# A change to a kernel

A Trainium2 kernel in Tile. Each change is traced through the code before it is run; then its result is given, and at the end why.

## The inputs

From the reference program:

~~~python
D_MODEL = 1024
BATCH = 1
SEQ = 256
DEPTH = 2
CTX_LEN = 256
GRID_W = 64
FOURIER_WIDTH = D_MODEL // 4
FOURIER_GROUPS = 4
FOURIER_GROUP_DIM = FOURIER_WIDTH // FOURIER_GROUPS
POOL_WINDOWS = (2, 4, 8, 16)
POOL_WIDTH = D_MODEL // 4
POOL_GROUP_DIM = POOL_WIDTH // len(POOL_WINDOWS)
HEAD_DIM = 64
Q_WIDTH = D_MODEL // 2
N_HEADS = Q_WIDTH // HEAD_DIM
N_KV_HEADS = N_HEADS // 4
GQA_GROUP = N_HEADS // N_KV_HEADS
KV_WIDTH = N_KV_HEADS * HEAD_DIM
ROPE_THETA = 10000.0
ROPE_AX_FREQS = HEAD_DIM // 4
Q_BLOCK = 128
N_BRANCHES = 3
OFF_P = FOURIER_WIDTH
OFF_Q = OFF_P + POOL_WIDTH
OFF_K = OFF_Q + Q_WIDTH
OFF_V = OFF_K + KV_WIDTH
OFF_G = OFF_V + KV_WIDTH
IN_COLS = OFF_G + N_BRANCHES * D_MODEL
PEER_HEADS = 8
PEER_KEYS = 128
PEER_EXPERTS = PEER_KEYS * PEER_KEYS
PEER_TOPK = 16
PEER_KEY_DIM = 128
PEER_QDIM = 2 * PEER_KEY_DIM
PEER_CHUNK = 128
EPS = 1e-6
MIX_WIDTH = 2 * D_MODEL
BLOCK = 128
SWA_HEADS = (MIX_WIDTH // 4) // HEAD_DIM
SWA_WINDOW = 128
def setup_inputs(seed=0):
    out = dict(first_inputs(seed))
    for name, value in second_inputs(seed + 1).items():
        if name != "x":
            out[name + "_2"] = value
    return out
def setup_inputs(seed=0):
    import zlib
    import numpy as np
    out = dict(_drawn_inputs(seed))
    spreads = {}
    factors = {'ctx': 2.732,
     'norm_mix': 4.743,
     'pool_scale': 6.209,
     'q_norm': 8.0,
     'k_norm': 8.0,
     'norm_ffn': 3.415,
     'swa_sinks_2': 8.0,
     'ssm_norm_w_2': 3.658,
     'norm_xq_w_2': 8.0,
     'norm_mem_w_2': 8.0}
    for name, (base, spread) in spreads.items():
        noise = np.random.default_rng([zlib.crc32(name.encode()), seed]).standard_normal(out[name].shape)
        drawn = base * np.exp(spread * noise) if base else spread * noise
        out[name] = jnp.asarray(drawn.astype(out[name].dtype))
    for name, factor in factors.items():
        out[name] = (out[name] * factor).astype(out[name].dtype)
    return out
~~~

## The kernel

This version passes the check below. Parts that the changes do not touch are left out, as marked.

~~~python
from contextlib import ExitStack
import numpy as np
import concourse.bass as bass
import concourse.tile as tile
from concourse import mybir
from concourse.masks import make_identity
F32 = mybir.dt.float32
FR = mybir.dt.float32r
BF = mybir.dt.bfloat16
I32 = mybir.dt.int32
U32 = mybir.dt.uint32
AF = mybir.ActivationFunctionType
OP = mybir.AluOpType
AX = mybir.AxisListType
D = 1024
L = 256
EPS = 1e-6
# ... lines 18 to 23 stand in the diff
KV1 = 16 - sum(NG[1:])
K_ = [KV1 + sum(NG[1:n]) for n in range(1, 7)]
# ... lines 26 to 32 stand in the diff
    return ap.to_broadcast(shape)
def r3(ap, a):
    return ap.rearrange("p (a b) -> p a b", a=a)
class Net:
    def __init__(self, tc, ins, outs, dbg=None):
        self.tc, self.nc, self.i, self.o = tc, tc.nc, ins, outs
        self.dbg = dbg or {}
        self.es = ExitStack()
        self.rr = 0
# ... lines 42 to 47 stand in the diff
    def setup(self):
        nc, es, i = self.nc, self.es, self.i
        c = self.cst = self.pool(es, "cst")
        self.wp = self.pool(es, "wp")
        self.sm = self.pool(es, "sm", bufs=4)
        self.ps = self.pool(es, "ps", space=bass.MemoryType.PSUM)
        self.dr = self.pool(es, "dr", space=bass.MemoryType.DRAM)
        self.ident = c.tile([128, 128], F32, name="ident")
        make_identity(nc, self.ident)
        self.identb = c.tile([128, 128], BF, name="identb")
        nc.vector.tensor_copy(self.identb, self.ident)
        self.eps = c.tile([128, 1], F32, name="eps")
        nc.vector.memset(self.eps, EPS)
        self.x = c.tile([128, 2, D], F32, name="x")
        self.xt = [self.x[:, t] for t in range(2)]
# ... lines 63 to 68 left out
    def weave(units, fill=iter(()), per=1, width=3):
        units, live = list(units), []
        while units or live:
            new = []
            if units and len(live) < width:
                u = units.pop(0)
# ... lines 75 to 87 left out
    def split(self, src, hi, lo, scale=None):
        nc = self.nc
        if scale is None:
            nc.scalar.copy(hi, src)
            nc.vector.tensor_sub(lo, src, hi.bitcast(F32))
        else:
            nc.scalar.activation(hi, src, AF.Copy, scale=scale)
            nc.vector.scalar_tensor_tensor(lo, src, scale, hi.bitcast(F32), op0=OP.mult, op1=OP.subtract)
# ... lines 96 to 99 left out
    def plan(self):
        i = self.i
        for l in range(2):
# ... lines 103 to 108 left out
            yield "mix", l, p
            p = [i["wq"][l, m] for m in range(16)] + [i["peer_uT"][l, c] for c in range(WHOLE[l], AHEAD[l])]
            for c in range(128):
                p += [i["peer_uT"][l, c]] if c >= AHEAD[l] else []
                p += [i["peer_v2"][l, c - LAG]] if c >= LAG else []
            p += [i["peer_v2"][l, c] for c in range(128 - LAG, 128)]
            yield "peer", l, p
        for l in range(2):
# ... lines 117 to 120 left out
            yield "hybrid", l, p
            yield "memory", l, [i["w_mq"][l, m] for m in range(8)] + [i["w_mo"][l, n, j] for j in range(4) for n in range(2)]
    def fetch(self):
        while self.todo and len(self.ready) < WB:
            src = self.todo.pop(0)
# ... lines 126 to 132 left out
            self.ready.append((src, hi, lo))
    def wload(self, ap, k):
        self.fetch()
        src, hi, lo = self.ready.pop(0)
        assert src.tensor.name == ap.tensor.name and src.offset == ap.offset, (src, ap)
        return r3(hi, k), r3(lo, k)
    def mm3(self, ps, a, b, start, stop):
        (ah, al), (bh, bl) = a, b
        mm = self.nc.tensor.matmul
        mm(ps, ah, bh, start=start, stop=False)
        mm(ps, ah, bl, start=False, stop=False)
        self.last = mm(ps, al, bh, start=False, stop=stop).ins
    def proj_T(self, ps, hT, src, t0=0, w=256):
        wh, wl = self.wload(src, 8)
        s = slice(t0, t0 + w)
        for k in range(8):
            self.mm3(ps, (wh[:, k], wl[:, k]), (hT[0][:, k, s], hT[1][:, k, s]), k == 0, k == 7)
    def proj_tok(self, *args, **kw):
        for _ in self.proj_tok_steps(*args, **kw):
            pass
    def proj_tok_steps(self, pss, hT, srcs, w=512, tiles=None, js=None, start=True, stop=True):
        nk = 1024 // w
        for j, src in enumerate(srcs):
            wh, wl = self.wload(src, nk)
            for n, t in enumerate(tiles or range(len(pss))):
                s = slice(t * 128, t * 128 + 128)
                for k in range(nk):
                    kk = (js[j] if js else j) * nk + k
# ... lines 161 to 188 stand in the diff
            self.nc.vector.tensor_scalar(dg, self.ident, rs[:, t:t + 1], None, op0=OP.mult)
            dgs.append(dg)
        return dgs
    def normed_T(self, tiles, hi, lo, pool, scale, shift=None, full=None, dgs=None):
        nc = self.nc
        n = len(tiles)
        dgs = dgs or self.norm_diag(tiles, pool)
        for k in range(8):
            ps = self.psum()
            for t, y in enumerate(tiles):
                nc.tensor.matmul(ps[:, t * 128:(t + 1) * 128], y[:, k * 128:(k + 1) * 128], dgs[t], start=True, stop=True)
            if lo is None:
                nc.scalar.activation(hi[0][:, k], ps[:, :n * 128], AF.Copy, scale=scale(k, 0))
                nc.vector.tensor_scalar(hi[1][:, k], ps[:, :n * 128], scale(k, 1), None, op0=OP.mult)
                continue
            if shift is None:
                self.split(ps[:, :n * 128], hi[:, k], lo[:, k], scale(k, 0))
                continue
            h = pool.tile([128, 512], F32, tag="hrow", name="hrow", bufs=2) if full is None else full[:, k]
            for t in range(0, n, 2):
                s = slice(t * 128, (t + 2) * 128)
                nc.scalar.activation(h[:, s], ps[:, s], AF.Identity, bias=shift(k, t), scale=scale(k, t))
            nc.vector.tensor_copy(hi[:, k], h[:, :n * 128])
            nc.vector.tensor_sub(lo[:, k], h[:, :n * 128], hi[:, k].bitcast(F32))
    def rowvec(self, pool, name, n, l):
        t = pool.tile([128, n], F32, name="rv_" + name)
        ap = self.i[name]
        self.nc.sync.dma_start(t, bass.AP(tensor=ap.tensor, offset=ap.offset + l * n, ap=[[0, 128], [1, n]]))
        return t
    def mem_h(self, p, np_):
# ... lines 219 to 223 left out
        mem = p.tile([128, 2, D], F32, name="memx")
# ... lines 225 to 228 left out
    def mem_kv(self, l, steps, p=None):
        nc, i, mm = self.nc, self.i, self.nc.tensor.matmul
        if p:
            h = p.tile([128, 8, 256], F32, tag="mnT", name="mnT", bufs=1)
            nc.gpsimd.dma_start(h.rearrange("p a b -> p (a b)"), self.memd[l])
            hT = [h[:, k] for k in range(8)]
        else:
            hT = self.gap.pop(0)
        for s in steps:
            w = r3(self.gap.pop(0) if not p and s == steps[0] else self.mem_w(l, s), 8)
            pt = self.psum(True)[:, :256]
            for t in range(s // 8 + 1):
                for k in range(8):
                    if s < 8:
                        mm(pt, w[:, k], hT[k], start=k == 0, stop=k == 7)
                    else:
                        mm(pt[:, t * 128:t * 128 + 128], hT[k][:, t * 128:t * 128 + 128], w[:, k], start=k == 0, stop=k == 7)
            if p:
                o = p.tile([128, 256], F32, tag="mo", name="mo", bufs=2)
            else:
                o = self.wp.tile([128, 1024], F32, tag="raw", name="raw", bufs=RB)[:, :256]
            nc.scalar.copy(o, pt)
            if s < 8:
                nc.gpsimd.dma_start(self.kvd[l][0, :, s * 256:s * 256 + 256], o)
            else:
                nc.gpsimd.dma_start(r3(self.kvd[l][1], 2)[:, :, s * 128 - 1024:s * 128 - 896], r3(o, 2))
    def mem_w(self, l, s):
        return self.wraw(self.i["w_mv" if s > 7 else "w_mk"][l, s % 8])
    def gap_load(self, key):
        l, steps = GAPS[key]
        h = [r3(self.wraw(self.memd[l, :, n * 1024:n * 1024 + 1024]), 4) for n in range(2)]
        self.gap += [[a[:, k] for a in h for k in range(4)], self.mem_w(l, steps[0])]
    def gap_fill(self, *key):
        if key in GAPS:
            with self.tc.issue_after(self.last):
                self.mem_kv(*GAPS[key])
    def first_setup(self, es):
        nc, i = self.nc, self.i
        p = self.f1 = self.pool(es, "f1")
        self.ctx = p.tile([128, 2, D], F32, name="ctx")
# ... lines 269 to 273 left out
        self.xt += [self.ctx[:, t] for t in range(2)]
# ... lines 275 to 297 left out
    def bcast_col(self, out, modT, ch, stream, pool, f=1.0):
        nc = self.nc
        m = modT[:, ch, :, stream]
        if f != 1.0:
            m = pool.tile([128, 8], F32, tag="mf", name="mf", bufs=2)
            nc.vector.tensor_scalar(m, modT[:, ch, :, stream], f, None, op0=OP.mult)
# ... lines 304 to 309 left out
    def mod_scale(self, modT, ch, gname, l, pool):
# ... lines 311 to 314 left out
        for k in (slice(0, 4), slice(4, 8)):
            nc.vector.tensor_scalar(sc[:, k], modT[:, ch, k], 1.0, None, op0=OP.add)
            nc.vector.tensor_tensor(sc[:, k], sc[:, k], bc(gT[:, k, None], [128, 4, 2]), op=OP.mult)
        return sc
    def headnorm(self, ps, nh, pool):
# ... lines 320 to 322 left out
        nc.scalar.activation(sq[:, :w], ps, AF.Square)
        ss = self.sm.tile([128, 8], F32, tag="hs", name="hs")
        nc.vector.tensor_reduce(ss[:, :nh], r3(sq[:, :w], nh), AX.X, OP.add)
        sd = self.sm.tile([128, 8], F32, tag="hd", name="hd")
        nc.scalar.activation(sd[:, :nh], ss[:, :nh], AF.Sqrt, bias=self.eps, scale=1.0 / 64)
        rs = self.sm.tile([128, 8], F32, tag="hr", name="hr")
        nc.vector.reciprocal(rs[:, :nh], sd[:, :nh])
        qn = pool.tile([128, 512], F32, tag="qn", name="qn", bufs=1)
        nc.vector.tensor_tensor(r3(qn[:, :w], nh), r3(ps, nh), bc(rs[:, :nh, None], [128, nh, 64]), op=OP.mult)
        return qn[:, :w]
    def rope(self, out, src, cos, sin, nh, nb, f, pool):
# ... lines 334 to 339 left out
        for j in range(2):
            for b in range(nb):
                nc.vector.tensor_tensor(t5[:, :, b, j], s5[:, :, b, 1 - j], bc(n4[:, None, b, j], [128, nh, f]), op=OP.mult)
        nc.vector.tensor_tensor(r3(out, nh), r3(src, nh), bc(cos[:, None, :], [128, nh, 64]), op=OP.mult)
        nc.vector.tensor_add(out, out, t[:, :w])
    def rope_tables1(self, l, p, rope1):
# ... lines 346 to 348 left out
        nc.sync.dma_start(g, bass.AP(tensor=q.tensor, offset=q.offset + l * 128, ap=[[0, 128], [64, 2], [1, 64]]))
# ... lines 350 to 374 left out
    def softmax_row(self, tp, ps, scale, bufs):
        nc = self.nc
        mx = self.sm.tile([128, 1], F32, tag="mx", name="mx")
        sm = self.sm.tile([128, 1], F32, tag="smm", name="smm")
        nc.vector.tensor_reduce(mx, ps, AX.X, OP.max)
        nc.vector.tensor_scalar(mx, mx, -scale, None, op0=OP.mult)
        p = tp.tile([128, 512], F32, tag="p", name="p", bufs=bufs)[:, :ps.shape[1]]
        nc.scalar.activation(p, ps, AF.Exp, bias=mx, scale=scale, accum_out=sm)
        nc.vector.reciprocal(sm, sm)
        nc.scalar.activation(p, p, AF.Copy, scale=sm)
        return p
    def mix(self, l, both):
        nc, i = self.nc, self.i
        T, TB = 512, 512 if both else 256
        nt = TB // 128
        with ExitStack() as es:
            modT = self.modT = self.ada[l][1]
            ap = self.pool(es, f"mix{l}")
# ... lines 393 to 405 left out
            kp = self.pool(ek, f"mixk{l}", side="right")
# ... lines 407 to 417 left out
            with ExitStack() as en:
                mp = self.pool(en, "mkh", side="right") if l == 0 else None
                self.gap_fill("mix", l)
                np_ = self.pool(en, f"nrm{l}", side="right")
                self.normed_T(self.xt, hT[0], hT[1], np_, lambda k, t: sc[:, k, t // 2:t // 2 + 1],
                              lambda k, t: modT[:, 0, k, t // 2:t // 2 + 1])
                pss = self.banks(nt)
                self.proj_tok(pss, hT, [i["w_fp"][l, j] for j in range(4)])
                if l == 0:
                    self.mem_h(mp, np_)
            with ExitStack() as ea:
                tp = self.pool(ea, f"mixa{l}", side="right")
                f = tp.tile([128, nt, 512], F32, name="fp")
                rope = self.rope_tables1(l, tp, rope1)
                for t in range(nt):
                    self.evac(f[:, t], pss[t])
# ... lines 434 to 446 left out
            if l == 0:
                self.ada.append(self.ada_start(1))
                mp = self.pool(es, "adaw", side="right")
                more = (self.ada_part(self.ada[n // 12], [n % 12], mp) for n in range(6, 12 + ADA))
            gp = self.pool(es, f"mixg{l}", side="right")
            acc = gp.tile([128, 8, TB], F32, name="macc")
            with ExitStack() as ea:
                tp = self.pool(ea, f"mixt{l}", side="right")
                gates = self.gates_fp(l, tp, hT, frT, plT, acc, TB, more)
# ... lines 456 to 460 left out
            tp = self.pool(es, f"mixc{l}", side="right")
            m2 = [tp.tile([128, D], F32, name=f"m2_{s}") for s in range(nt // 2)]
# ... lines 463 to 465 left out
            for m in range(8):
                pg, py = self.psum(m % 2), self.psum(m % 2)
                self.proj_T(pg[:, :TB], hT, i["w_g"][l, 2, m], 0, TB)
                if m % 2 == 0:
                    wb = self.wload(i["w_ao"][l, m // 2], 8)
                for j in range(4):
                    k = (m % 2) * 4 + j
                    self.mm3(py[:, :TB], (wb[0][:, k], wb[1][:, k]), (oT[0][:, j], oT[1][:, j]), j == 0, j == 3)
                next(more, 0)
                sig = self.gate(tp, pg, py, TB)
                nc.vector.tensor_add(sig, sig, acc[:, m])
                self.split(sig, mT[0][:, m], mT[1][:, m])
            for n in range(2):
                pss = self.banks(nt)
                self.proj_tok(pss, mT, [i["w_out"][l, n, j] for j in range(4)])
                c = slice(n * 512, n * 512 + 512)
                for t in range(nt):
# ... lines 483 to 488 stand in the diff
        sig = tp.tile([128, 512], F32, tag="sig", name="sig", bufs=2)[:, :TB]
        self.nc.scalar.activation(sig, pg[:, :TB], AF.Tanh, scale=0.5)
        out = sig if out is None else out
        self.nc.vector.scalar_tensor_tensor(out, sig, 1.0, py[:, :TB], op0=OP.add, op1=OP.mult)
        return out
    def gates_fp(self, l, tp, hT, frT, plT, acc, TB, more):
        nc, i = self.nc, self.i
        for m in range(8):
            wb = self.wload(i["w_fpo"][l, m], 4)
            for g, src in enumerate((frT, plT)):
                pg, py = self.psum(True), self.psum(True)
                self.proj_T(pg[:, :TB], hT, i["w_g"][l, g, m], 0, TB)
                for j in range(2):
                    k = g * 2 + j
                    self.mm3(py[:, :TB], (wb[0][:, k, :128], wb[1][:, k, :128]), (src[0][:, j], src[1][:, j]), j == 0, j == 1)
                next(more, 0)
                sig = self.gate(tp, pg, py, TB, acc[:, m] if g == 0 else None)
                if g:
                    nc.vector.tensor_add(acc[:, m], acc[:, m], sig)
                yield True
    def qk_unit(self, tp, rope, ps, t, gi, out, v):
# ... lines 510 to 512 left out
        s = slice(t * 128, t * 128 + 128)
# ... lines 514 to 517 left out
        else:
            nc.vector.tensor_tensor(r3(r, nh), r3(q, nh), bc(kg[:, gi, None, :], [128, nh, 64]), op=OP.mult)
# ... lines 520 to 529 left out
    def attn1_unit(self, tp, qT, kT, v, oT, st, j, qt):
# ... lines 531 to 553 left out
        s = slice(q0, q0 + 128)
        self.split(po[:, :128], oT[0][:, j, s], oT[1][:, j, s])
    def fourier(self, tp, f, st, ch, frT, cseq, cch):
        nc = self.nc
        s = slice(st * 256, st * 256 + 256)
# ... lines 559 to 570 left out
    def pool_branch(self, tp, f, st, ch, pw, pscale, plT, band):
        nc = self.nc
        s = slice(st * 256, st * 256 + 256)
# ... lines 574 to 585 left out
    def peer(self, l, both):
        nc, i = self.nc, self.i
        NT = 4 if both else 2
        nd = 3 if both else 2
        T, TD = NT * 128, nd * 128
        xt, modT = self.xt, self.modT
        with ExitStack() as es:
            pa = self.pool(es, f"pa{l}")
            lp = self.pool(es, f"lp{l}")
# ... lines 595 to 601 left out
            mp = self.pool(em, "mkv") if both else None
            vp = self.pool(er, "vp", side="right")
            v16 = [vp.tile([128, 16, 16], F32, name=f"v16_{t}") for t in range(NT)]
            i16 = [vp.tile([128, 16, 16], U32, name=f"i16_{t}") for t in range(NT)]
            self.gap_fill("peer", l)
            with ExitStack() as e2:
                np_ = self.pool(e2, "nrm2", side="right")
                self.normed_T(xt[:NT], hT[0], hT[1], np_, lambda k, t: sc[:, k, t // 2:t // 2 + 1],
                              lambda k, t: modT[:, 3, k, t // 2:t // 2 + 1], h32)
            top = [vp.tile([128, 8, 16], F32, name=f"top{t}") for t in range(NT)]
            pos = [vp.tile([128, 8, 16], U32, name=f"pos{t}") for t in range(NT)]
            with ExitStack() as e2:
                np_ = self.pool(e2, "wqp", side="right")
                scs, made = {}, []
                for cg in range(5):
                    qT = np_.tile([128, 4, 512], F32, tag="pq", name="pq", bufs=2) if cg < 4 else None
                    for c in range(4 if cg < 4 else 1):
# ... lines 619 to 622 left out
                        if c == 0 and cg:
                            for t in range(NT):
# ... lines 625 to 632 left out
                        keys = np_.tile([128, 4, 128], F32, tag="keys", name="keys", bufs=2)
                        nc.gpsimd.dma_start(keys, i["keysT"][l, cg])
                    if cg:
                        for t in range(NT):
                            sc = scs[cg - 1, t]
                            for c in range(4):
                                n = (cg - 1) * 4 + c
                                self.top16(np_, sc[:, c * 128:c * 128 + 128], v16[t][:, n], i16[t][:, n], "tk")
                            self.candidates(np_, v16[t], top[t], pos[t], cg - 1)
            with ExitStack() as e2:
                rp = self.pool(e2, "rt", side="right")
                self.iota128 = rp.tile([128, 128], F32, name="iota128")
                nc.sync.dma_start(self.iota128, i["iota128"])
                self.iota8 = rp.tile([128, 128, 8], BF, name="iota8")
                nc.vector.tensor_copy(self.iota8, bc(self.iota128[:, :, None], [128, 128, 8]))
                if both:
                    self.mem_kv(0, range(NG[0], 16), mp)
                for t in range(NT):
                    self.soft(rp, top[t])
                for t in range(NT):
                    self.route(rp, top[t], pos[t], i16[t], t, l, wd if t < nd else None, idx, gg)
            er.close()
            if both:
                self.mem_kv(1, range(KV1), mp)
            ahead = AHEAD[l]
            gs = [self.expert_in(lp, l, c, hT, h32, TD, c < WHOLE[l]) for c in range(ahead)]
            em.close()
            acc = [[self.psum(t == 2 and n) for n in range(2)] for t in range(nd)]
            gp = self.pool(es, f"gp{l}", side="right")
            gat = self.gathered(gp, hT, idx, gg, TD) if nd < NT else None
            nb = TD // 16
            ready = {}
            done = 0
            for c in range(128):
# ... lines 667 to 669 left out
                                              wd[:, :, c * 16:c * 16 + 128].rearrange("b p x -> p b x"))
                g = gs[c] if c < ahead else self.expert_in(lp, l, c, hT, h32, TD, False)
                a = gp.tile([128, TD], F32, tag="A", name="A", bufs=2)
                mul = nc.vector.tensor_tensor(r3(a, nb), r3(g, nb), win[:, :, c % 8], op=OP.mult)
                ah = gp.tile([128, TD], FR, tag="Ah", name="Ah", bufs=LAG + 1)
                al = gp.tile([128, TD], FR, tag="Al", name="Al", bufs=LAG + 1)
                self.split(a, ah, al)
                ready[c] = ah, al
                while gat and done < max(c - 11, 0) * 128 // 116:
                    done += 1
                    with self.tc.issue_after(dma.ins), self.tc.issue_after(mul.ins):
                        next(gat)
                if c == 122:
# ... lines 683 to 696 stand in the diff
                        o = gp.tile([128, D], F32, tag="gat", name="gat", bufs=5)[:, :512]
                        nc.vector.tensor_mul(o, m5[t // 2][:, d], acc[t][n])
                    else:
# ... lines 700 to 705 stand in the diff
        ps = self.psum(True)
        if whole:
            u = r3(self.wraw(self.i["peer_uT"][l, c]), 8)
            for k in range(8):
                self.nc.tensor.matmul(ps[:, :TD], u[:, k], h32[:, k], start=k == 0, stop=k == 7)
        else:
            u = self.wload(self.i["peer_uT"][l, c], 8)
            for k in range(8):
                self.mm3(ps[:, :TD], (u[0][:, k], u[1][:, k]), (hT[0][:, k, :TD], hT[1][:, k, :TD]), k == 0, k == 7)
        g = lp.tile([128, TD], F32, tag="G", name="G", bufs=15 if TD > 256 else 36)
        self.nc.scalar.activation(g, ps[:, :TD], AF.Gelu_apprx_tanh)
        return g
    def gathered(self, gp, hT, idx, gg, t0):
        nc, i = self.nc, self.i
        h2 = gp.tile([128, D], F32, tag="h2", name="h2", bufs=1)
# ... lines 721 to 729 left out
        acc = self.gacc = gp.tile([128, D], F32, tag="gacc", name="gacc", bufs=1)
        for n in range(256):
            s = n % 128
            u = gp.tile([128, D], F32, tag="gat", name="gat", bufs=5)
            nc.gpsimd.indirect_dma_start(out=u, out_offset=None, in_=i["peer_u" if n < 128 else "peer_v"],
                                         in_offset=bass.IndirectOffsetOnAxis(ap=idx[:, s:s + 1], axis=0))
            if n < 128:
                nc.vector.scalar_tensor_tensor(u, u, 1.0, h2, op0=OP.mult, op1=OP.mult, accum_out=a[:, s:s + 1])
            elif s == 0:
                nc.vector.tensor_scalar(acc, u, ga[:, 0:1], None, op0=OP.mult)
            else:
                nc.vector.scalar_tensor_tensor(acc, u, ga[:, s:s + 1], acc, op0=OP.mult, op1=OP.add)
# ... lines 742 to 765 left out
    def soft(self, rp, top):
# ... lines 767 to 773 left out
        V.tensor_tensor(top, top, bc(gs[:, :, None], [128, 8, 16]), op=OP.mult)
    def route(self, rp, top, pos, i16, t, l, wd, idx, gg):
# ... lines 776 to 779 left out
        for n, (op, x) in enumerate(((OP.logical_shift_right, 4), (OP.logical_shift_right, 2), (OP.bitwise_and, 12),
# ... lines 781 to 786 left out
        V.scalar_tensor_tensor(pf[:, 2], pf[:, 0], 3.5, pf[:, 2], op0=OP.is_lt, op1=OP.mult)
# ... lines 788 to 791 left out
        for a in range(2):
            for j in range(16):
                pr = rp.tile([128, 8, 16], BF, tag="pr", name="pr", bufs=6)
                V.scalar_tensor_tensor(pr, r3(ab[:, a], 8), float(j), bc(ib[:, :, a, j, None], [128, 8, 16]), op0=OP.is_equal, op1=OP.mult)
                pr = pr.rearrange("p h s -> p (h s)")
                o = ps[:, a * 128:a * 128 + 128]
                if wd is None:
# ... lines 799 to 802 left out
        if wd is None:
            ef = rp.tile([128, 2, 128], F32, tag="ef", name="ef")
            nc.scalar.copy(ef, r3(ps[:, :256], 2))
            V.scalar_tensor_tensor(ef[:, 0], ef[:, 0], 128.0, ef[:, 1], op0=OP.mult, op1=OP.add)
# ... lines 807 to 817 left out
        for b in range(8):
            wb = rp.tile([128, 128, 16], F32, tag="wb", name="wb", bufs=2)
            for q in range(4):
# ... lines 821 to 829 left out
                for j in range(4):
                    jj = q % 2 * 4 + j
                    if jj % 3 == 1:
                        V.tensor_scalar(og[:, j], o2[:, :, jj], eT[:, 1, t0 + j:t0 + j + 1], None, op0=OP.mult)
                    else:
                        nc.scalar.activation(og[:, j], o2[:, :, jj], AF.Copy, scale=eT[:, 1, t0 + j:t0 + j + 1])
# ... lines 836 to 838 left out
    def second_setup(self, es):
        nc, i = self.nc, self.i
        p = self.s1 = self.pool(es, "s1")
# ... lines 842 to 849 left out
    def softplus(self, out, x, p, sign):
# ... lines 851 to 854 left out
        nc.scalar.activation(e, e, AF.Exp, scale=-1.0)
# ... lines 856 to 859 left out
        nc.vector.tensor_scalar(r, z2, 2.0 / 17, 2.0 / 15, op0=OP.mult, op1=OP.add)
# ... lines 861 to 864 left out
        nc.vector.tensor_scalar(e, x, float(sign), 0.0, op0=OP.mult, op1=OP.max)
        nc.vector.tensor_add(out, r, e)
    def normT(self, hT, wname, l, p):
        with ExitStack() as en:
            np_ = self.pool(en, "nrm", side="right")
            g = p.tile([128, 8], F32, tag="gT", name="gT")
            self.nc.sync.dma_start(g, self.i[wname][l])
            self.normed_T(self.xt[:2], hT[0], hT[1], np_, lambda k, t: g[:, k:k + 1])
    def pair_unit(self, tp, j, qT, kT_of, v_of, fox, c4, gT, yT, y0):
        nc = self.nc
        ps = [self.psum() for _ in range(2)]
        mx, nm, sm = (self.sm.tile([128, 2, 2], F32, tag="b" + n, name="b" + n) for n in ("mx", "nm", "sm"))
        for n, qt in enumerate((1, 0)):
            nk = (qt + 1) * 128
            for a in range(2):
# ... lines 880 to 882 left out
                if fox is not None:
# ... lines 884 to 888 left out
                if fox is None and qt == 1:
# ... lines 890 to 893 left out
        if fox is None:
            nc.vector.scalar_tensor_tensor(mx, mx, 0.125, c, op0=OP.mult, op1=OP.max)
            nc.vector.tensor_scalar(nm, mx, -1.0, None, op0=OP.mult)
# ... lines 897 to 900 left out
        for n, nk in enumerate((256, 128)):
            p = tp.tile([128, 2, nk], F32, tag=f"bp{n}", name="bp", bufs=2)
            for a in range(2):
                nc.scalar.activation(p[:, a], ps[n][:, a * nk:(a + 1) * nk], AF.Exp, bias=nm[:, n, a:a + 1],
                                     scale=0.125 if fox is None else 1.0, accum_out=sm[:, n, a:a + 1])
            P.append(p)
        if fox is None:
            es = self.sm.tile([128, 2, 2], F32, tag="bes", name="bes")
            nc.vector.tensor_add(es, c, nm)
            nc.scalar.activation(es, es, AF.Exp)
            nc.vector.tensor_add(sm, sm, es)
        nc.vector.reciprocal(sm, sm)
        for n, p in enumerate(P):
            nc.vector.tensor_tensor(p, p, bc(sm[:, n, :, None], list(p.shape)), op=OP.mult)
        yield True
        pTs = []
        for a in range(2):
            pt = self.psum()
            for m, (n, kb) in enumerate(((1, 0), (0, 0), (0, 1))):
# ... lines 920 to 932 left out
    def conv_unit(self, l, cp, hT, cw, m, xs, bcT):
# ... lines 934 to 939 left out
        acc = cp.tile([128, 256], F32, tag="cacc", name="cacc", bufs=3)
        nc.scalar.activation(acc, ps, AF.Identity, bias=cw[:, m, 4:5], scale=cw[:, m, 3:4])
        for w in range(3):
            nc.vector.scalar_tensor_tensor(acc, u[:, w:w + 256], cw[:, m, w:w + 1], acc, op0=OP.mult, op1=OP.add)
        if m >= 8:
            self.silu = nc.scalar.activation(bcT[:, m - 8], acc, AF.Silu).ins
            return
        self.silu = nc.scalar.activation(acc, acc, AF.Silu).ins
        yield True
        pt = self.psum()
        for t in range(2):
            nc.tensor.transpose(pt[:, t * 128:t * 128 + 128], acc[:, t * 128:t * 128 + 128], self.ident)
        self.evac(xs[:, :, m * 128:m * 128 + 128], r3(pt[:, :256], 2))
    def rope_unit(self, pp, ps, t, gi, out, va):
# ... lines 954 to 956 left out
        s = slice(t * 128, t * 128 + 128)
# ... lines 958 to 971 left out
    def hybrid(self, l):
        nc, i = self.nc, self.i
        with ExitStack() as es:
            ap = self.pool(es, f"hyb{l}")
# ... lines 976 to 978 left out
            sz = bp.tile([128, 2, D], F32, name="sz")
# ... lines 980 to 989 left out
            xs = bp.tile([128, 2, D], F32, name="xs")
# ... lines 991 to 996 left out
            al = self.rowvec(bp, "a_log_2", 16, l)
# ... lines 998 to 1005 left out
            with ExitStack() as ec:
                self.gap_fill("hybrid", l)
                self.normT(hT, "nm2T", l, bp)
                pp = self.pool(ec, f"hyp{l}", side="right")
# ... lines 1010 to 1015 left out
                for k in range(8):
                    c = slice(k * 24, k * 24 + 24)
                    self.mm3(ps[:24, :256], (wf[0][:, c], wf[1][:, c]), (hT[0][:, k], hT[1][:, k]), k == 0, k == 7)
# ... lines 1019 to 1027 left out
                with self.tc.issue_after(self.silu):
                    self.softplus(nlf, fd[:, :, 0:8], pp, -1.0)
                    self.softplus(dt, fd[:, :, 8:24], pp, 1.0)
                    nc.scalar.activation(al, al, AF.Exp)
# ... lines 1032 to 1037 left out
            at = self.pool(eb, f"hyt{l}", side="right")
            ssd = self.ssd_units(l, at, dt, al, dsk, xs, bcT)
# ... lines 1040 to 1048 left out
            pso = [[self.psum(True) for _ in range(2)], [self.psum() for _ in range(2)]]
            out = self.hybrid_out(l, pso, yT)
# ... lines 1051 to 1063 left out
    def hybrid_fill(self, l, hT, sz, qbT, kbT, vb):
        nc, i = self.nc, self.i
        for n in range(2):
            pss = [self.psum(True) for _ in range(2)]
            for _ in self.proj_tok_steps(pss, hT, [i["w2z"][l, n, j] for j in range(4)]):
                yield True
            for t in range(2):
                z = sz[:, t, n * 512:n * 512 + 512]
                nc.scalar.activation(z, pss[t], AF.Tanh, scale=0.5)
                nc.vector.scalar_tensor_tensor(z, z, 1.0, pss[t], op0=OP.add, op1=OP.mult)
        for c in range(8):
            ps = self.psum(True)[:, :256]
            self.proj_T(ps, hT, i["w2qk"][l, c])
            if c < 4:
                nc.scalar.activation(qbT[:, c], ps, AF.Copy, scale=0.125)
            else:
                nc.scalar.copy(kbT[0:64, 2 * (c - 4)], ps[0:64])
                nc.vector.tensor_copy(kbT[64:128, 2 * (c - 4) + 1], ps[64:128])
            yield True
        pss = [self.psum(True) for _ in range(2)]
        for _ in self.proj_tok_steps(pss, hT, [i["w2v"][l, j] for j in range(4)]):
            yield True
        for t in range(2):
            self.evac(vb[:, t], pss[t])
    def hybrid_out(self, l, pso, yT):
        nc, i = self.nc, self.i
        for _ in range(3):
            yield True
        for n, js in ((0, OUT[:6]), (0, OUT[6:]), (1, OUT)):
            for j in js:
# ... lines 1094 to 1102 stand in the diff
        nc.tensor.matmul(ps[:, 8:16], self.tri[:, 0], nlf[:, 0], start=True, stop=True)
        nc.tensor.matmul(ps[:, 0:8], self.tri[:, 1], nlf[:, 0], start=True, stop=False)
        nc.tensor.matmul(ps[:, 0:8], self.tri[:, 0], nlf[:, 1], start=False, stop=True)
        nc.vector.tensor_scalar(cq4, ps[:, :16].rearrange("p (n j a) -> p j n a", n=2, j=4), -1.0, None, op0=OP.mult)
        return
        yield
    def ssd_units(self, l, bp, dt, al, dsk, xs, bcT):
        nc = self.nc
        h16 = lambda a: r3(a, 16)
        dtA = bp.tile([128, 2, 16], F32, name="dtA")
        nc.vector.scalar_tensor_tensor(dtA, dt, -1.0, bc(al[:, None, :], [128, 2, 16]), op0=OP.mult, op1=OP.mult)
        nacs = bp.tile([128, 2, 16], F32, name="nacs")
        eac = bp.tile([128, 16], F32, name="eac")
        st = bp.tile([128, 2, 512], F32, name="st")
        def pre():
# ... lines 1118 to 1123 left out
            nc.vector.tensor_scalar(nacs, acs[:, 0:2], -1.0, None, op0=OP.mult)
# ... lines 1125 to 1129 left out
            xdd = bp.tile([128, D], F32, name="xdd")
            nc.vector.tensor_tensor(h16(xdd), h16(xs[:, 0]), bc(dst[:, :, None], [128, 16, 64]), op=OP.mult)
# ... lines 1132 to 1141 left out
        def unit(t, g):
            d, s = slice(g * 512, g * 512 + 512), slice(t * 128, t * 128 + 128)
# ... lines 1144 to 1148 left out
            for q in range(2):
                pa = self.psum()
                dec = bp.tile([128, 4, 128], F32, tag="dec", name="dec", bufs=3)
                for a in range(4):
# ... lines 1153 to 1157 left out
                    nc.vector.scalar_tensor_tensor(dec[:, a], dec[:, a], dt[:, t, h:h + 1], cb, op0=OP.mult, op1=OP.mult)
# ... lines 1159 to 1165 left out
            if t == 1:
                ps = self.psum()
                nc.tensor.matmul(ps, bcT[:, 2 + g, s], st[:, g], start=True, stop=True)
                o = bp.tile([128, 512], F32, tag="junk", name="yoff", bufs=2)
                nc.vector.tensor_tensor(r3(o, 8), r3(ps, 8), bc(eac[:, g * 8:g * 8 + 8, None], [128, 8, 64]), op=OP.mult)
            y = xs[:, t, d]
            nc.vector.tensor_tensor(r3(y, 8), r3(y, 8), bc(dsk[:, g * 8:g * 8 + 8, None], [128, 8, 64]), op=OP.mult)
            nc.vector.tensor_add(y, y, py)
            if t == 1:
                nc.vector.tensor_add(y, y, o)
        return [pre()] + [unit(t, g) for t in range(2) for g in range(2)]
    def ssd_out(self, l, bp, xs, sz, yT):
        nc = self.nc
        g = bp.tile([128, 8], F32, name="gTs")
        nc.gpsimd.dma_start(g, self.i["ssmT"][l])
# ... lines 1181 to 1187 stand in the diff
        nc, i = self.nc, self.i
        with ExitStack() as es:
            ap = self.pool(es, f"mem{l}")
            kT = ap.tile([128, 8, 256], F32, name="mkT")
            v = ap.tile([128, 2, D], F32, name="mvt")
            nc.gpsimd.dma_start(kT.rearrange("p a b -> p (a b)"), self.kvd[l][0])
            nc.gpsimd.dma_start(v.rearrange("p a b -> p (a b)"), self.kvd[l][1])
            qT = ap.tile([128, 8, 256], F32, name="mqT")
            hq = [ap.tile([128, 8, 256], FR, name=n) for n in ("hqh", "hql")]
            oT = [ap.tile([128, 8, 256], FR, name=n) for n in ("moh", "mol")]
            self.gap_fill("memory", l)
            self.normT(hq, "nmqT", l, ap)
            def unit(h):
                ps = self.psum()
                for qt in range(2):
                    for k in range(2):
# ... lines 1204 to 1219 left out
                        nc.tensor.matmul(po[:, dc * 256:dc * 256 + 256], v[:, kb, c * 128:c * 128 + 128], pT[:, kb],
                                         start=kb == 0, stop=kb == 1)
                self.split(r3(po, 2), oT[0][:, h * 2:h * 2 + 2], oT[1][:, h * 2:h * 2 + 2])
            def products():
                for m in range(8):
                    ps = self.psum(True)
                    self.proj_T(ps[:, :256], hq, i["w_mq"][l, m])
                    self.evac(qT[:, m], ps[:, :256])
                    if m % 2 or m == 0:
                        yield True
                pso = [[self.psum(n == 0) for _ in range(2)] for n in range(2)]
                for j in range(4):
                    for n in range(2):
# ... lines 1233 to 1251 stand in the diff
            p = self.pool(es, "fin")
# ... lines 1253 to 1263 stand in the diff
            with ExitStack() as es:
                self.first_setup(es)
                self.kvd = [self.dr.tile([2, 128, 2048], F32, name=f"kvd{l}") for l in range(2)]
                self.ada = [self.ada_start(0)]
                self.ada_part(self.ada[0], (0, 2, 1, 3))
                self.fetch()
                for l in range(2):
                    self.mix(l, l == 0)
                    self.peer(l, l == 0)
            self.xt = self.xt[:2]
            with ExitStack() as es:
                self.second_setup(es)
                for l in range(2):
                    self.hybrid(l)
                    self.memory(l)
                self.final()
def lay(w, cols):
    k, c = w.shape
    nk = 1024 // cols
    a = w.reshape(k // 128 // nk, nk, 128, c // cols, cols).transpose(3, 0, 2, 1, 4)
    return np.ascontiguousarray(a).reshape(c // cols, k // 128 // nk, 128, 1024)
def consts():
    out = {}
    f32 = np.float32
    inv = (f32(10000.0) ** (-np.arange(16, dtype=f32) / f32(16))).astype(f32)
    t = np.arange(L)
    row = (t // 64).astype(f32)[:, None] * inv
    col = (t % 64).astype(f32)[:, None] * inv
    cos = [np.cos(a.astype(np.float64)) for a in (row, col)]
    sin = [np.sin(a.astype(np.float64)) for a in (row, col)]
    C = np.concatenate([cos[0], cos[0], cos[1], cos[1]], 1)
# ... lines 1295 to 1306 left out
    for g, w in enumerate((2, 4, 8, 16)):
# ... lines 1308 to 1326 left out
def layout(inp):
    a = {k: np.asarray(v) for k, v in inp.items()}
    o = consts()
    tok = lambda x: np.ascontiguousarray(x.reshape(2, 128, D).transpose(1, 0, 2))
# ... lines 1331 to 1355 left out
    o["peer_u"] = a["peer_u"].reshape(2 * NE, D)
    o["peer_v"] = a["peer_v"].reshape(2 * NE, D)
    o["peer_uT"] = st(lambda l: a["peer_u"][l].reshape(128, 128, 8, 128).transpose(0, 3, 2, 1).reshape(128, 128, 1024))
    o["peer_v2"] = a["peer_v"].reshape(2, 128, 128, 1024)
    w2 = a["w_in_2"]
    cut = lambda l, *rs: np.concatenate([w2[l][:, b:e] for b, e in rs], 1)
# ... lines 1362 to 1380 left out
def kernel(**inputs):
# ... lines 1382 to 1386 left out
    outs = {"out_0_dram": nc.dram_tensor("out_0_dram", (L, D), F32, kind="ExternalOutput").ap()}
# ... lines 1388 to 1390 left out
    return r.results[0]["out_0_dram"].reshape(1, L, D)
~~~

## The check

Each version is built for the chip and then run in the instruction-level simulator with its race detector on. The run must end, and the outputs must be finite and agree with the reference within bounds. A version can fail by a data race, a semaphore race, a deadlock, NaN or inf, wrong values, a read of memory that it has not written, or a refusal by the build. The simulator fills memory that was never written with NaN and refuses most reads of bytes that still belong to an earlier tile. Tile gives a tile its slot at its first write; tiles of one tag take their slots in the order in which the code first writes them, while other ready work may be reordered; a deadlock over slots is found when the kernel is built. The race detector takes semaphore waits and drains, with what follows from them, as order. Queue order serves between TensorE's matmuls and transposes, except in the row-tile case below; on another engine it does not order a compute instruction's write after an earlier compute instruction's read, whatever the distance. It also counts as data races, when nothing orders them, two engines on one PSUM bank and 32-partition quadrant, reads included; two matmuls from different row tiles of one tiling mode into one bank and quadrant; and two Pool instructions in which different Q7 cores both read or both write the same 16 partitions, the cores being counted from each operand's start partition. A wait on an engine's compute instruction covers its earlier compute instructions. Most reads of SBUF or PSUM bytes last written under another tensor's name are refused, padding included.

## Change 1, to the kernel above

~~~diff
--- before.py
+++ after.py
@@ -18,6 +18,7 @@
 NEG = -1e30
 NE = 16384
 RB, WB = 5, 4
+TAIL = 2
 LAG = 2
 OUT = (4, 5, 6, 7, 0, 1, 2, 3)
 NG = [2, 4, 2, 2, 2, 3]
@@ -26,7 +27,7 @@
 GAPS = {k: (1, range(K_[n], K_[n + 1])) for n, k in enumerate((("mix", 1), ("peer", 1), ("hybrid", 0), ("memory", 0), ("hybrid", 1))) if NG[n + 1]}
 GAPS["peer", 0] = (0, range(0, NG[0]))
 ADAF = ((4,), (5,)), ((9,), (10,), (11,))
-ADA = 9
+ADA = 8
 AHEAD = 13, 30
 WHOLE = 0, 16
 def bc(ap, shape):
@@ -42,6 +43,7 @@
         self.turn = True
         self.ready = []
         self.gap = []
+        self.ssq = None
         self.todo = [ap for n, l, p in self.plan() for ap in ([(n, l)] if (n, l) in GAPS else []) + p]
     def pool(self, es, name, bufs=1, side=None, **kw):
         return es.enter_context(self.tc.tile_pool(name=name, bufs=bufs, side=side, reuse_waits="tile", **kw))
@@ -161,28 +163,32 @@
                     self.mm3(pss[n][:, :w], (hT[0][:, kk, s], hT[1][:, kk, s]), (wh[:, k], wl[:, k]),
                              start and j == 0 and k == 0, stop and j == len(srcs) - 1 and k == nk - 1)
             yield
-    def inv_rms(self, tiles, pool, early=True):
+    def squares(self, x, t, n, junk):
+        nc = self.nc
+        if self.ssq is None:
+            self.ssq = self.sm.tile([128, 4, 2], F32, tag="ss", name="ss")
+        xh, o = x[:, n * 512:n * 512 + 512], self.ssq[:, t, n:n + 1]
+        if t % 2 == 0:
+            nc.scalar.activation(junk, xh, AF.Square, accum_out=o)
+        else:
+            nc.vector.scalar_tensor_tensor(junk, xh, 1.0, xh, op0=OP.mult, op1=OP.mult, accum_out=o)
+        if t == n == 0:
+            nc.scalar.activation(self.sm.tile([128, 1], F32, tag="sq0", name="sq0"), o, AF.Sqrt)
+    def inv_rms(self, tiles, pool):
         nc = self.nc
         n = len(tiles)
-        ss = self.sm.tile([128, 4, 2], F32, tag="ss", name="ss")
-        for h in range(2):
+        for h in range(2 if self.ssq is None else 0):
             for t, x in enumerate(tiles):
-                xh = x[:, h * 512:h * 512 + 512]
-                junk = pool.tile([128, 512], F32, tag="junk", name="junk", bufs=2)
-                if t % 2 == 0:
-                    nc.scalar.activation(junk, xh, AF.Square, accum_out=ss[:, t, h:h + 1])
-                else:
-                    nc.vector.scalar_tensor_tensor(junk, xh, 1.0, xh, op0=OP.mult, op1=OP.mult, accum_out=ss[:, t, h:h + 1])
-            if early and h == 0:
-                nc.scalar.activation(self.sm.tile([128, 1], F32, tag="sq0", name="sq0"), ss[:, 0, 0:1], AF.Sqrt)
+                self.squares(x, t, h, pool.tile([128, 512], F32, tag="junk", name="junk", bufs=2))
+        ss, self.ssq = self.ssq, None
         sd = self.sm.tile([128, 4], F32, tag="sd", name="sd")
         nc.vector.tensor_add(sd[:, :n], ss[:, :n, 0], ss[:, :n, 1])
         nc.scalar.activation(sd[:, :n], sd[:, :n], AF.Sqrt, bias=self.eps, scale=1.0 / D)
         rs = self.sm.tile([128, 4], F32, tag="rs", name="rs")
         nc.vector.reciprocal(rs[:, :n], sd[:, :n])
         return rs
-    def norm_diag(self, tiles, pool, early=True):
-        rs = self.inv_rms(tiles, pool, early)
+    def norm_diag(self, tiles, pool):
+        rs = self.inv_rms(tiles, pool)
         dgs = []
         for t in range(len(tiles)):
             dg = pool.tile([128, 128], F32, tag="dg", name="dg", bufs=len(self.xt))
@@ -483,6 +489,7 @@
                     tmp = tp.tile([128, 512], F32, tag="upd", name="upd", bufs=2)
                     nc.vector.tensor_mul(tmp, m2[t // 2][:, c], pss[t])
                     nc.vector.tensor_add(self.xt[t][:, c], self.xt[t][:, c], tmp)
+                    self.squares(self.xt[t], t, n, pss[t])
         self.dump(f"x_mix{l}", self.x)
         self.dump(f"ctx_mix{l}", self.ctx)
     def gate(self, tp, pg, py, TB, out=None):
@@ -683,14 +690,17 @@
                     m5 = [gp.tile([128, D], F32, tag=("m5", "h2")[st], name="m5", bufs=1) for st in range(NT // 2)]
                     for st in range(NT // 2):
                         self.bcast_col(m5[st], modT, 5, st, gp)
-                vs = [(b, self.wload(i["peer_v2"][l, b], 2), ready.pop(b))
-                      for b in (range(127 - LAG, 128) if c == 127 else [c - LAG] if c >= LAG else [])]
-                for t in range(nd):
-                    for n in range(2):
-                        for b, v, (ah, al) in vs:
-                            s = slice(t * 128, t * 128 + 128)
-                            self.mm3(acc[t][n], (ah[:, s], al[:, s]), (v[0][:, n], v[1][:, n]), b == 0, b == 127)
-            for t in range(NT):
+                bs = [[b] for b in range(max(c - LAG, 0), c - LAG + 1)]
+                if c == 127:
+                    bs = [[b] for b in range(c - LAG, 128 - TAIL)] + [range(128 - TAIL, 128)]
+                for b2 in bs:
+                    vs = [(b, self.wload(i["peer_v2"][l, b], 2), ready.pop(b)) for b in b2]
+                    for t in range(nd):
+                        for n in range(2):
+                            for b, v, (ah, al) in vs:
+                                s = slice(t * 128, t * 128 + 128)
+                                self.mm3(acc[t][n], (ah[:, s], al[:, s]), (v[0][:, n], v[1][:, n]), b == 0, b == 127)
+            for t in [*range(nd, NT), *range(nd)]:
                 for n in range(2):
                     d = slice(n * 512, n * 512 + 512)
                     if t < nd:
@@ -700,6 +710,7 @@
                         o = self.gacc[:, d]
                         nc.vector.tensor_mul(o, o, m5[t // 2][:, d])
                     nc.vector.tensor_add(xt[t][:, d], xt[t][:, d], o)
+                    self.squares(xt[t], t, n, acc[t][n] if t < nd else o)
         self.dump(f"x_peer{l}", self.x)
         self.dump(f"ctx_peer{l}", self.ctx)
     def expert_in(self, lp, l, c, hT, h32, TD, whole):
@@ -1094,9 +1105,7 @@
                 self.proj_tok(pso[n], yT, [i["w2o"][l, n, j]], js=[j], start=j == OUT[0], stop=j == OUT[-1])
                 yield True
             if js[-1] == OUT[-1]:
-                c = slice(n * 512, n * 512 + 512)
-                for t in range(2):
-                    nc.vector.tensor_add(self.xt[t][:, c], self.xt[t][:, c], pso[n][t])
+                self.add_half(n, pso[n])
     def fox_sums(self, nlf, cq4):
         nc = self.nc
         ps = self.psum()
@@ -1181,7 +1190,7 @@
         ys = [xs[:, t] for t in range(2)]
         for t in range(2):
             nc.vector.scalar_tensor_tensor(ys[t], ys[t], 0.5, sz[:, t], op0=OP.mult, op1=OP.mult)
-        dgs = self.norm_diag(ys, bp, False)
+        dgs = self.norm_diag(ys, bp)
         yield True
         self.normed_T(ys, yT[0][:, 8:], yT[1][:, 8:], bp, lambda k, t: g[:, k:k + 1], dgs=dgs)
     def memory(self, l):
@@ -1233,19 +1242,20 @@
                         self.proj_tok(pso[n], oT, [i["w_mo"][l, n, j]], js=[j], start=j == 0, stop=j == 3)
                         if n or j < 3:
                             continue
-                        self.memory_add(0, pso[0])
+                        self.add_half(0, pso[0])
                     yield True
-                self.memory_add(1, pso[1])
+                self.add_half(1, pso[1])
             work = products()
             next(work), next(work)
             self.weave((unit(h) for h in range(4)), work)
             for _ in work:
                 pass
         self.dump(f"x2_mem{l}", self.x)
-    def memory_add(self, n, pss):
+    def add_half(self, n, pss):
         c = slice(n * 512, n * 512 + 512)
         for t in range(2):
             self.nc.vector.tensor_add(self.xt[t][:, c], self.xt[t][:, c], pss[t])
+            self.squares(self.xt[t], t, n, pss[t])
     def final(self):
         nc = self.nc
         with ExitStack() as es:
@@ -1253,11 +1263,15 @@
             ap = self.i["final_norm_w_2"]
             g = p.tile([128, D], F32, name="fg")
             nc.sync.dma_start(g, bass.AP(tensor=ap.tensor, offset=ap.offset, ap=[[0, 128], [1, D]]))
+            y = p.tile([128, 2, 2, 512], F32, name="y")
+            for t in range(2):
+                nc.vector.tensor_mul(y[:, t, 0], self.xt[t][:, :512], g[:, :512])
             rs = self.inv_rms(self.xt[:2], p)
             for t in range(2):
-                y = p.tile([128, D], F32, name=f"y{t}")
-                nc.vector.scalar_tensor_tensor(y, self.xt[t], rs[:, t:t + 1], g, op0=OP.mult, op1=OP.mult)
-                nc.sync.dma_start(self.o["out_0_dram"][t * 128:t * 128 + 128, :], y)
+                nc.scalar.activation(y[:, t, 0], y[:, t, 0], AF.Copy, scale=rs[:, t:t + 1])
+                nc.vector.scalar_tensor_tensor(y[:, t, 1], self.xt[t][:, 512:], rs[:, t:t + 1], g[:, 512:], op0=OP.mult, op1=OP.mult)
+                for n in range(2):
+                    nc.sync.dma_start(self.o["out_0_dram"][t * 128:t * 128 + 128, n * 512:n * 512 + 512], y[:, t, n])
     def build(self):
         self.setup()
         with self.es:
~~~

### Trace

1. Hunks, in order.
 - Constants: `TAIL = 2` is new. `ADA` goes from 9 to 8, and `ADAF` stays as context.
 - `Net`: `self.ssq = None`.
 - `squares` is split out of `inv_rms`. Tags "ss" and "sq0" are in `sm` (bufs=4), and the `early` argument goes.
 - `mix`: `squares` after each update, with `pss[t]` (PSUM) as junk.
 - `peer`: the last-trip product loop is regrouped by `TAIL`, the update order becomes `[*range(nd, NT), *range(nd)]`, and `squares` writes junk to `acc[t][n]` or `gacc`.
 - `hybrid_out` and `memory`: both use `add_half`, with `squares` into `pss[t]`.
 - `ssd_out`: `norm_diag` without `False`.
 - `final`: one `y` [128, 2, 2, 512], half of it scaled on ScalarE, and four stores.

2. `ADA`. The printed use is `for n in range(6, 12 + ADA)` with `self.ada_part(self.ada[n // 12], [n % 12], mp)`. With 9, n runs 6..20: layer 0 parts 6..11, then layer 1 parts 0..8. With 8, n runs 6..19: layer 0 parts 6..11, then layer 1 parts 0..7. The other printed sources are `self.ada_part(self.ada[0], (0, 2, 1, 3))` and the table `ADAF = ((4,), (5,)), ((9,), (10,), (11,))`. Layer 0 is 0..3, 4..5 and 6..11, exactly twelve. Layer 1 was 0..8 and 9..11, exactly twelve. Now it is 0..7 and 9..11, so part 8 has no printed producer.

3. Does `next(more, 0)` drain everything, so that the count matters? `gates_fp` calls it 8 × 2 = 16 times and the last loop of `mix` 8 times, so 24 calls exceed both 15 and 14 items. All items are drawn under either constant, and nothing draws a fifteenth item now. The lines that walk `ADAF`, and the bodies of `ada_start` and `ada_part`, are left out.

4. What does part 8 hold? `modT[:, ch, k, stream]` is indexed with ch 0 (mix shift), 3 (ffn shift) and 5 (ffn gate), each with eight 128-wide k, so a 6 × 1024 vector. Twelve parts make two per channel, so part 8 is ch 4, k 0..3. Layer 0 fits: parts 0..3 cover ch 0 and 1, which the first norm needs before anything else. `mod_scale` reads `modT[:, ch, k]` for `slice(0, 4)` and `slice(4, 8)`. The ffn scale must be ch 4, the channel between shift 3 and gate 5, though its call is among the lines left out. In `peer(1)` that read finds four k columns that no printed instruction wrote. This stays open as a finding.

5. `ssq` lifecycle. Could a later norm take the wrong sums?
 - mix(0) starts with None, so `range(2 if self.ssq is None else 0)` fills t 0..3 for both halves, and `ss, self.ssq = self.ssq, None` clears it.
 - The end of mix(0) writes 4 × 2 cells, and peer(0) norms 4 tiles.
 - peer(0) ends with t = 3, 0, 1, 2, and mix(1) norms 4 tiles.
 - mix(1) writes t 0, 1, and peer(1) norms 2. peer(1) writes 2 and hybrid(0) norms 2.
 - In `hybrid`, `normT` clears the sums. `ssd_out` norms `ys` before its products: `OUT` begins 4, 5, 6, 7, which with nk = 2 are kk 8..15, the `yT[8:]` that `ssd_out` produces. `add_half(0, ...)` comes only after j = 3, the last of `OUT`, so `ys` takes fresh sums.
 - memory norms hybrid's sums, the next hybrid takes memory's, and `final` takes the last.
 Every cell read has been written, so this closes.

6. Junk in PSUM. ScalarE Square and VectorE `scalar_tensor_tensor` write F32 [128, 512] into one bank. The Trainium skill's PSUM page allows both engines to write 4-byte dtypes, and the two tensor inputs of the VectorE form are the same SBUF slice, starting in one quadrant. The skill also says such writes leave the accumulate bits unchanged; the visible next groups open with start true, so the junk is not added. Does the write overtake the read of the same bank? `tensor_mul(tmp, ..., pss[t])` feeds `tensor_add` into `xt[t]`, which feeds `xh`. Those are true data dependencies, and Tile also tracks the write after read on `pss[t]`, so each gets a wait. For t even, ScalarE waits for VectorE through `xt`, so the bank has no second concurrent engine. `add_half` reads `pss[t]` inside the add that produces `xh`: same ordering. This closes.

7. `gacc` junk, t = 3 in peer(0): the multiply writes `o`, the add reads it, and `squares` (t odd, VectorE) overwrites `o` after reading the new `xt`. The chain through `xt` orders that write. `gacc` is finished by then: at c = 127, (127 − 11) × 128 // 116 = 128 steps have been drawn, and neither that line nor the generator is changed. The `sq0` read of `ssq[:, 0, 0:1]` follows the square that writes it, even with t = 3 first.

8. The product loop. c = 0 gives range(0, −1) and c = 1 gives range(0, 0), both empty. c = 2 gives [0], and c = 64 gives [62]. At c = 127, `range(125, 126)` gives [125] and then [126, 127]. `plan` lists `v2[c-LAG]` after `uT[c]`, then v2 126 and 127, so the `wload` assertion sees 125, 126, 127 in order. Two loaded weights are held at once instead of three, against WB = 4. `ready.pop(b)` meets each key once, start is b == 0, and stop is b == 127. This closes.

9. `ssd_out` now issues the extra Sqrt into "sq0", a written tile that nothing reads, with four slots that release after the write. `junk` still comes from the pool passed in. No "sq0" or "junk" slot of this norm is held across a wait.

10. `final`. `y` is 2 × 2 × 512 × 4 = 8 KiB, equal to the former `y0` and `y1`, and the junk tiles no longer appear there since `ssq` is set. `y[:, t, 0]` is written by VectorE, scaled in place by ScalarE with a [128, 1] scale, then stored. `y[:, t, 1]` comes from the other half of `xt` and `g`. The four stores cover columns 0..511 and 512..1023 of both row blocks. Correct.

11. Weighing. The sum-of-squares plumbing, the PSUM scratch writes, the tail regrouping and the new store all close. What remains is step 4: the constants that covered twelve parts exactly now skip layer 1 part 8, and the dependent read is certain on every schedule. If the columns are untouched, the simulator meets a read of unwritten bytes in `mod_scale` of layer 1, before any wrong number is compared. A bias preloaded into `modT` would turn it into wrong values, and a left-out use of `ADA` could supply part 8; neither is printed. The forecast is a read of never-written memory.

Verdict before the run: it reads memory that it has not written, or goes out of bounds (chance of passing: 29 in 100).

### Result

The version read memory that it had not written, or went out of bounds.

~~~text
RuntimeError: Attempt to read data for sbuf tensor modT_1149 (id: 208) accessed memory that's uninitialized
~~~

## Trying a fix

Steps 2 and 4 found this: `modT_1149` (id 208) is likely layer 1's modulation tile, read where part 8 belongs, which no printed line produces at `ADA = 8`. The repair restores 9; `ADAF` is walked by left-out code, so extending a tuple there rests on unseen handling.

~~~diff
--- before.py
+++ after.py
@@ -28,5 +28,5 @@
 GAPS["peer", 0] = (0, range(0, NG[0]))
 ADAF = ((4,), (5,)), ((9,), (10,), (11,))
-ADA = 8
+ADA = 9
 AHEAD = 13, 30
 WHOLE = 0, 16
~~~

With 9, `range(6, 21)` makes layer 0 parts 6 to 11 and layer 1 parts 0 to 8, and `ADAF` adds 9 to 11, twelve in all. The 24 draws cover the 15 items. The load order returns to the one that passed. What could remain is a fault hidden so far in the PSUM scratch writes, the carried `ssq` or the split stores in `final`; the trace closes each, so passing is likely. Chance of passing: 87 in 100.

The patched version passed the check.

The run confirms that `ADA = 9` ends the refused read and that the rest of the change passes with it; the patched version was not run on a chip. The patch cures the fault and gives up only the shorter count. Part 8 listed in `ADAF` might also serve, but the code that walks it is left out, as the try said, and no run tested that.

## Why change 1 failed

The checker's rule decides the case: a version can fail by a read of memory that it has not written. The check states it. Before the change these lines were protected by the same `ADAF` together with a count of 9, which left no part without a producer. That `mod_scale` is the reader stays likely rather than shown, since `ada_part` and the lines that walk `ADAF` are left out.

A chip would be harmed too (not run): by the code, that part of the modulation is never computed, so its reader, likely the layer's ffn norm, would use whatever the tile held.

The trace in hindsight. Steps 2 and 4 decided it, and the pass of the patched version, which differs in that one constant, bears them out. Recounted, 14 items against 24 calls of `next(more, 0)` in step 3 holds, as do [125] and [126, 127] in step 8, 128 in step 7 and 8 KiB in step 10. The two runs settle step 11's doubt whether a preload or a left-out use of `ADA` covers the gap: neither does. Step 4 rested on left-out lines for the channel-4 call and for the part-to-column map, an inference that the tile's name supports without proving. The trace named no second fault, and none showed once the first was gone.

To carry over. When a constant splits a fixed set of pieces between two producers, as `ADA` and `ADAF` split the twelve parts, list the pieces each one makes after the edit and check that every piece still has a writer before its read.
